# A change to a kernel

A Trainium2 kernel in Tile. Each change is traced through the code before it is run; then its result is given, and at the end why.

## The inputs

From the reference program:

~~~python
D_MODEL = 1024
BATCH = 1
SEQ = 512
DEPTH = 2
N_A = DEPTH // 2
N_B = DEPTH - N_A
MIX_W = D_MODEL
MEM_W = D_MODEL
IN_W = MIX_W + MEM_W
POOL_WINDOWS = (2, 4, 8, 16)
N_POOL = len(POOL_WINDOWS)
POOL_C = MIX_W // N_POOL
DIFF_HEADS = 4
DIFF_HD = 128
DIFF_VD = 2 * DIFF_HD
Q_BLOCK = 128
SUBLN_EPS = 1e-5
ROPE_THETA = 500000.0
ROT_DIM = DIFF_HD // 4
N_MEM = 256
MEM_HEADS = 4
MEM_HD = MEM_W // MEM_HEADS
D_FF = ((8 * D_MODEL // 3 + 255) // 256) * 256
NORM_EPS = 1e-6
kernel_name = "yoco_pool_diffattn_memory_block"
_drawn_inputs = setup_inputs
def setup_inputs(seed: int = 0) -> dict:
    key = jax.random.key(seed)
    ks = jax.random.split(key, 24)
    f32 = jnp.float32
    def nrm(k, shape, fan_in):
        return jax.random.normal(k, shape, f32) * (fan_in ** -0.5)
    def gain(k, shape):
        return 1.0 + 0.02 * jax.random.normal(k, shape, f32)
    return {
        "x": jax.random.normal(ks[0], (BATCH, SEQ, D_MODEL), f32),
        "mem": jax.random.normal(ks[1], (BATCH, N_MEM, D_MODEL), f32),
        "w_in": nrm(ks[2], (DEPTH, D_MODEL, IN_W), D_MODEL),
        "w_out": nrm(ks[3], (DEPTH, IN_W, D_MODEL), IN_W),
        "g_mix": gain(ks[4], (DEPTH, D_MODEL)),
        "g_ffn": gain(ks[5], (DEPTH, D_MODEL)),
        "w_gate": nrm(ks[6], (DEPTH, D_MODEL, D_FF), D_MODEL),
        "w_up": nrm(ks[7], (DEPTH, D_MODEL, D_FF), D_MODEL),
        "w_down": nrm(ks[8], (DEPTH, D_FF, D_MODEL), D_FF),
        "g_mem": gain(ks[9], (DEPTH, D_MODEL)),
        "w_mem_kv": nrm(ks[10], (DEPTH, D_MODEL, 2 * MEM_W), D_MODEL),
        "pool_w": nrm(ks[11], (N_A, N_POOL, POOL_C, POOL_C), POOL_C),
        "pool_scale": 1.0 + 0.1 * jax.random.normal(ks[12], (N_A, MIX_W), f32),
        "g_kv": gain(ks[13], (D_MODEL,)),
        "w_kv": nrm(ks[14], (D_MODEL, DIFF_HEADS * 2 * DIFF_HD + DIFF_HEADS * DIFF_VD), D_MODEL),
        "lam_q1": 0.1 * jax.random.normal(ks[15], (N_B, DIFF_HD), f32),
        "lam_k1": 0.1 * jax.random.normal(ks[16], (N_B, DIFF_HD), f32),
        "lam_q2": 0.1 * jax.random.normal(ks[17], (N_B, DIFF_HD), f32),
        "lam_k2": 0.1 * jax.random.normal(ks[18], (N_B, DIFF_HD), f32),
        "g_subln": gain(ks[19], (N_B, DIFF_VD)),
        "g_final": gain(ks[20], (D_MODEL,)),
    }
def setup_inputs(seed=0):
    import zlib
    import numpy as np
    out = dict(_drawn_inputs(seed))
    spreads = {}
    factors = {'g_mix': 3.506,
     'g_ffn': 2.816,
     'g_mem': 8.0,
     'g_kv': 4.97,
     'g_subln': 8.0,
     'g_final': 2.945}
    for name, (base, spread) in spreads.items():
        noise = np.random.default_rng([zlib.crc32(name.encode()), seed]).standard_normal(out[name].shape)
        drawn = base * np.exp(spread * noise) if base else spread * noise
        out[name] = __import__('jax').numpy.asarray(drawn.astype(out[name].dtype))
    for name, factor in factors.items():
        out[name] = (out[name] * factor).astype(out[name].dtype)
    return out
~~~

## The kernel

This version passes the check below.

~~~python
import math
from contextlib import ExitStack
import concourse.bass as bass
import concourse.tile as tile
from concourse import mybir
from concourse._compat import with_exitstack
F32 = mybir.dt.float32
F32R = mybir.dt.float32r
BF16 = mybir.dt.bfloat16
I32 = mybir.dt.int32
AF = mybir.ActivationFunctionType
ALU = mybir.AluOpType
AX = mybir.AxisListType
P = 128
D = 1024
S = 512
NM = 256
DFF = 2816
KD = D // P
KF = DFF // P
NT = S // P
HEADS = 4
HD = 128
WINDOWS = (2, 4, 8, 16)
NORM_EPS = 1e-6
SUBLN_EPS = 1e-5
LAMBDA_INIT = 0.8 - 0.6 * math.exp(-0.3 * 1)
G_MIX, G_FFN, G_MEM, G_KV, G_FINAL, G_POOL, G_SUB = 0, 16, 32, 48, 56, 64, 72
N_GAIN = 74
N_ACT = 54
N_TMP = 9
N_WR = 3
N_WH = 3
AHEAD = 2
R_SM = 5.0
R_T = 2.2
R_DP = 5.5
R_DS = 3.2
R_N = 2.7
R_X = 1.0
R_ROPE = 7.5
class Pace:
    def __init__(self):
        self.now, self.due = 0.0, {}
    def at(self, event, delay=0.0):
        self.due[event] = self.now + delay
    def when(self, ready):
        return ready if isinstance(ready, float) else self.due.get(ready, math.inf)
    def run(self, tasks):
        tasks = [[t, self.now] for t in tasks]
        while tasks:
            task = next((t for t in tasks if self.when(t[1]) <= self.now), None)
            if task is None:
                self.now = min(self.when(t[1]) for t in tasks)
                assert self.now < math.inf
                continue
            task[1] = self.now
            step = next(task[0], None)
            if step is None:
                tasks.remove(task)
            elif step[0] == "pe":
                self.now += step[1]
                task[1] = self.now
            elif step[0] == "rest":
                task[1] = self.now + step[1]
            elif step[0] == "need":
                task[1] = step[1]
            else:
                tasks.insert(0, [step[1], self.now])
@with_exitstack
def trunk(ctx, tc, xT, memT, w_in, w_out, w_out1, w_gate, w_up, w_down, w_mk, w_mv, pool_w, w_k, w_v,
          gains, lams, c_ident, c_mask, c_rope, c_cnt, out):
    nc = tc.nc
    V, A = nc.vector, nc.scalar
    pace = Pace()
    const = ctx.enter_context(tc.tile_pool(name="const", bufs=1))
    res = ctx.enter_context(tc.tile_pool(name="res", bufs=1))
    act = ctx.enter_context(tc.tile_pool(name="act", bufs=N_ACT))
    big = ctx.enter_context(tc.tile_pool(name="big", bufs=2))
    wr = ctx.enter_context(tc.tile_pool(name="wr", bufs=N_WR))
    wh = ctx.enter_context(tc.tile_pool(name="wh", bufs=N_WH))
    wl = ctx.enter_context(tc.tile_pool(name="wl", bufs=N_WH))
    tmp = ctx.enter_context(tc.tile_pool(name="tmp", bufs=N_TMP))
    sml = ctx.enter_context(tc.tile_pool(name="sml", bufs=8))
    st = ctx.enter_context(tc.tile_pool(name="st", bufs=2))
    ps_mm = ctx.enter_context(tc.tile_pool(name="ps_mm", bufs=4, space=bass.MemoryType.PSUM))
    ps_sc = ctx.enter_context(tc.tile_pool(name="ps_sc", bufs=2, space=bass.MemoryType.PSUM))
    ps_tr = ctx.enter_context(tc.tile_pool(name="ps_tr", bufs=2, space=bass.MemoryType.PSUM))
    def at(name="a"):
        return act.tile([P, S], F32R, tag="a", name=name)
    def bt(name="b"):
        return big.tile([P, 4, S], F32R, tag="b", name=name)
    def tt(name="t"):
        return tmp.tile([P, S], F32, tag="t", name=name)
    def mmps(name="mm"):
        return ps_mm.tile([P, S], F32, tag="mm", name=name)
    def trps(name="tr"):
        return ps_tr.tile([P, S], F32, tag="tr", name=name)
    def small(n, name):
        return sml.tile([P, n], F32, tag=f"s{n}", name=name)
    f = lambda ap: ap.bitcast(F32)
    def mm(ps, l, r, start, stop):
        tc.keep_in_program_order(nc.tensor.matmul(ps, lhsT=l, rhs=r, start=start, stop=stop))
    def tr(out, in_):
        tc.keep_in_program_order(nc.tensor.transpose(out=out, in_=in_, identity=ident))
    def group(ps, terms, first=True, last=True):
        n = len(terms)
        for i, (l, r) in enumerate(terms):
            mm(ps, l, r, first and i == 0, last and i == n - 1)
            if i % 6 == 5 or i == n - 1:
                yield "pe", (i % 6 + 1) * r.shape[-1] / 2370
    def three(whi, wlo, xhi, xlo):
        return [(whi, xhi), (whi, xlo), (wlo, xhi)]
    def split(src, hi, lo, scale=None):
        if scale is None:
            A.copy(out=hi, in_=src)
            V.tensor_tensor(out=lo, in0=src, in1=f(hi), op=ALU.subtract)
        else:
            A.activation(out=hi, in_=src, func=AF.Copy, scale=scale)
            V.scalar_tensor_tensor(out=lo, in0=src, scalar=scale, in1=f(hi), op0=ALU.mult, op1=ALU.subtract)
    plan, loaded, used = [], [], [0]
    def load_w(src, kt, cols, pieces=1):
        raw = wr.tile([P, kt, cols], F32, tag="w", name="raw")
        hi = wh.tile([P, kt, cols], F32R, tag="w", name="whi")
        lo = wl.tile([P, kt, cols], F32R, tag="w", name="wlo")
        n = kt // pieces
        for i in range(pieces):
            s = slice(i * n, (i + 1) * n)
            nc.sync.dma_start(out=raw[:, s, :], in_=src[:, s, :])
            split(raw[:, s, :], hi[:, s, :], lo[:, s, :])
        return hi, lo
    def load_to(n):
        while len(loaded) < min(n, len(plan)):
            loaded.append(load_w(*plan[len(loaded)]))
    def weights():
        used[0] += 1
        load_to(used[0] + AHEAD)
        return loaded[used[0] - 1]
    def unit(loads, go, need=None):
        plan.extend(loads)
        return go, need
    def stream(units):
        for go, need in units:
            if need is not None:
                yield "need", need
            yield from go()
    g_sb = const.tile([P, N_GAIN], F32, name="g_sb")
    nc.scalar.dma_start(out=g_sb, in_=gains)
    def gain(base, k):
        return g_sb[:, base + k:base + k + 1]
    h = [res.tile([P, S], F32, tag=f"h{k}", name=f"h{k}") for k in range(KD)]
    ident = const.tile([P, P], F32, name="ident")
    ident_b = const.tile([P, P], BF16, name="ident_b")
    ones_d = const.tile([P, 2], F32, name="ones_d")
    V.memset(ones_d, 1.0 / D)
    ones_s = const.tile([P, 2], F32, name="ones_s")
    V.memset(ones_s, 1.0 / 256)
    A.copy(out=small(2, "warm"), in_=ones_s)
    class Sums:
        def __init__(self, n=S):
            self.n, self.first, self.acc = n, None, None
        def add(self, t):
            sq = tt("sq")[:, :self.n]
            A.activation(out=sq, in_=t, func=AF.Square)
            if self.first is None:
                self.first = sq
            elif self.acc is None:
                self.acc = tt("acc")[:, :self.n]
                V.tensor_tensor(out=self.acc, in0=self.first, in1=sq, op=ALU.add)
            else:
                V.tensor_tensor(out=self.acc, in0=self.acc, in1=sq, op=ALU.add)
    def columns(acc, n, ones, eps, name, more=None):
        ps = trps("ps_st")
        for i in range(n):
            mm(ps[:, 2 * i:2 * i + 2], acc[:, i * P:(i + 1) * P], ones, True, True)
        v, t = small(n, "var"), small(n, "nt")
        y = sml.tile([P, n], F32, tag=f"r{n}", name=name)
        if more is None:
            V.tensor_scalar_add(v, ps[:, 0:2 * n:2], eps)
        else:
            V.tensor_tensor(out=v, in0=ps[:, 0:2 * n:2], in1=more, op=ALU.add)
        V.tensor_scalar(out=y.bitcast(I32), in0=v.bitcast(I32), scalar1=-0.5, scalar2=float(0x5F3759DF),
                        op0=ALU.mult, op1=ALU.add)
        for _ in range(3):
            V.tensor_tensor(out=t, in0=v, in1=y, op=ALU.mult)
            V.scalar_tensor_tensor(out=t, in0=t, scalar=-0.5, in1=y, op0=ALU.mult, op1=ALU.mult)
            V.scalar_tensor_tensor(out=y, in0=t, scalar=1.5, in1=y, op0=ALU.add, op1=ALU.mult)
        return y
    def rows(cols, n):
        ps = trps("ps_row")
        for i in range(n):
            tr(ps[:, i * P:(i + 1) * P], cols[:, i:i + 1].broadcast_to([P, P]))
        return ps[:, :n * P]
    def norm_rows(sums, n, rest, event, dst, cols=None):
        yield "rest", rest
        y = columns(sums.acc, n, ones_d, NORM_EPS, "rc")
        if cols is not None:
            V.tensor_copy(out=cols, in_=y)
        yield "pe", 0.1
        yield "rest", R_N
        A.copy(out=dst, in_=rows(y, n))
        pace.at(event, 1.0)
        yield "pe", 0.4
    class Norm:
        def __init__(self, base):
            self.base, self.xs, self.sums = base, ([], []), Sums()
        def __call__(self, k):
            x_split(self.base, k, self.xs)
            self.sums.add(h[k])
    def x_split(base, k, xs):
        a, b = at(f"xh{k}"), at(f"xl{k}")
        split(h[k], a, b, gain(base, k))
        xs[0].append(a)
        xs[1].append(b)
    def tile_of(src, kt=KD, pieces=1):
        return [(src[:, ks:min(ks + KD, kt), :], min(KD, kt - ks), P, pieces) for ks in range(0, kt, KD)]
    def proj(ps, xs, kt=KD):
        for ks in range(0, kt, KD):
            n = min(KD, kt - ks)
            whi, wlo = weights()
            terms = []
            for k in range(n):
                terms += three(whi[:, k, :], wlo[:, k, :], xs[0][ks + k], xs[1][ks + k])
            yield from group(ps, terms, ks == 0, ks + n == kt)
    m_row = const.tile([P, NM], F32, name="m_row")
    m_col = const.tile([P, NM // P], F32, name="m_col")
    mem_x, mem_k, mem_v, mem_q = {}, {}, {}, {}
    mo = {0: [], 1: []}
    def mem_load(j):
        t = tt("memraw")
        nc.sync.dma_start(out=t.rearrange("p (k m) -> p k m", k=2), in_=memT[:, 2 * j:2 * j + 2, :])
        return t
    def mem_split(l, j, raw, ms):
        a, b = at("mh"), at("ml")
        for i in range(2):
            sl = slice(i * NM, (i + 1) * NM)
            split(raw[:, sl], a[:, sl], b[:, sl], gain(G_MEM + 8 * l, 2 * j + i))
            ms[0].append(a[:, sl])
            ms[1].append(b[:, sl])
    def mem_keys(l, n, need=None, pieces=1):
        def go():
            kh, kl = at("mkh"), at("mkl")
            pss = []
            for i in range(2):
                ps = mmps("mk")
                yield from proj(ps[:, :NM], mem_x[l])
                pss.append(ps)
            yield "need", "m_row"
            for i, ps in enumerate(pss):
                sl = slice(i * NM, (i + 1) * NM)
                t = tt("mk32")
                V.tensor_tensor(out=t[:, :NM], in0=ps[:, :NM], in1=m_row, op=ALU.mult)
                split(t[:, :NM], kh[:, sl], kl[:, sl])
            mem_k[l, n] = kh, kl
            pace.at(("mk", l, n), 2.5)
        return unit(tile_of(w_mk[l, 2 * n], pieces=pieces) + tile_of(w_mk[l, 2 * n + 1]), go, need)
    def token_major(src, xs, nt, cols, store, event, need=None):
        def go():
            w = [weights() for _ in range(2)]
            x, out = xs(), []
            for t2 in range(nt // 2):
                ps = mmps("v")
                a, b = at("vh"), at("vl")
                for m in range(2):
                    t = 2 * t2 + m
                    tk = slice(t * P, (t + 1) * P)
                    o = slice(m * 256, (m + 1) * 256)
                    terms = []
                    for k in range(KD):
                        whi, wlo = w[k // 4]
                        terms += three(x[0][k][:, tk], x[1][k][:, tk], whi[:, k % 4, :], wlo[:, k % 4, :])
                    yield from group(ps[:, o], terms)
                for m in range(2):
                    t = 2 * t2 + m
                    o = slice(m * 256, (m + 1) * 256)
                    split(ps[:, o], a[:, o], b[:, o], cols[:, t:t + 1])
                out.append((a, b))
            store[event[1:]] = out
            pace.at(event, 2.0)
        return unit([(src[c], 4, 256) for c in range(2)], go, need)
    def mem_values(l, n):
        return token_major(w_mv[l, n], lambda: mem_x[l], 2, m_col, mem_v, ("mv", l, n))
    def mem_queries(l, n, xs, need=None):
        def go():
            mem_q[l, n] = []
            for i in range(2):
                ps = mmps("mq")
                yield from proj(ps, xs())
                a, b = at("mqh"), at("mql")
                split(ps, a, b)
                mem_q[l, n].append((a, b))
            pace.at(("mq", l, n), 2.0)
        return unit(tile_of(w_in[l, KD + 2 * n]) + tile_of(w_in[l, KD + 2 * n + 1]), go, need)
    def mem_chain(l, scales):
        for n in range(HEADS):
            yield "need", ("mk", l, n)
            yield "need", ("mq", l, n)
            pos, neg = scales()
            kh, kl = mem_k[l, n]
            q = mem_q[l, n]
            probs = []
            for pair in range(NT // 2):
                ps = ps_sc.tile([P, 2, NM], F32, tag="sc", name="msc")
                for j in range(2):
                    sl = slice((2 * pair + j) * P, (2 * pair + j + 1) * P)
                    terms = []
                    for i in range(2):
                        kk = slice(i * NM, (i + 1) * NM)
                        terms += three(q[i][0][:, sl], q[i][1][:, sl], kh[:, kk], kl[:, kk])
                    yield from group(ps[:, j, :], terms)
                c = slice(2 * pair, 2 * pair + 2)
                mx, sm = small(2, "mx"), small(2, "sm")
                V.tensor_reduce(out=mx, in_=ps, axis=AX.X, op=ALU.max)
                V.tensor_tensor(out=mx, in0=mx, in1=neg[:, c], op=ALU.mult)
                p = tt("mp").rearrange("p (j m) -> p j m", j=2)
                for j in range(2):
                    A.activation(out=p[:, j, :], in_=ps[:, j, :], func=AF.Exp, bias=mx[:, j:j + 1],
                                 scale=pos[:, 2 * pair + j:2 * pair + j + 1], accum_out=sm[:, j:j + 1])
                V.reciprocal(out=sm, in_=sm)
                for j in range(2):
                    V.tensor_scalar_mul(p[:, j, :], p[:, j, :], sm[:, j:j + 1])
                probs.append(p)
            pace.at(("ms", l, n))
            t = bt("mpt")
            for pair, p in enumerate(probs):
                yield "rest", (R_SM, 1.0)[pair]
                ps = trps("mtr").rearrange("p (m j t) -> p m j t", m=2, j=2)
                for m in range(2):
                    for j in range(2):
                        tr(ps[:, m, j, :], p[:, j, m * P:(m + 1) * P])
                yield "pe", 0.5
                sl = slice(pair * NM, (pair + 1) * NM)
                split(ps.rearrange("p m j t -> p m (j t)"), t[:, 0:2, sl], t[:, 2:4, sl])
            yield "rest", R_T
            yield "need", ("mv", l, n)
            (vh, vl), = mem_v[l, n]
            for i in range(2):
                ps = mmps("mo")
                terms = []
                for m in range(2):
                    sl = slice(m * 256 + i * P, m * 256 + (i + 1) * P)
                    terms += three(vh[:, sl], vl[:, sl], t[:, m, :], t[:, 2 + m, :])
                yield from group(ps, terms)
                a, b = at("moh"), at("mol")
                split(ps, a, b)
                mo[l].append((a, b))
            pace.at(("mo", l, n), 2.0)
    def out_half(src, tiles, need=None, after=None):
        def one(j):
            def go():
                t = tiles()
                ps = mmps("wo")
                yield from proj(ps, ([a for a, _ in t], [b for _, b in t]))
                V.tensor_tensor(out=h[j], in0=ps, in1=h[j], op=ALU.add)
                if after is not None:
                    after(j)
            return unit(tile_of(src[j]), go, need)
        return [one(j) for j in range(KD)]
    def out_quarter(src, tiles, need=None, after=None):
        def two(jj):
            def go():
                t = tiles()
                whi, wlo = weights()
                for i in range(2):
                    j = 2 * jj + i
                    ps = mmps("wo")
                    sl = slice(i * P, (i + 1) * P)
                    terms = []
                    for k in range(4):
                        terms += three(whi[:, k, sl], wlo[:, k, sl], *t[k])
                    yield from group(ps, terms)
                    V.tensor_tensor(out=h[j], in0=ps, in1=h[j], op=ALU.add)
                    if after is not None:
                        after(j)
            return unit([(src[jj], 4, 256)], go, need)
        return [two(jj) for jj in range(KD // 2)]
    def ffn_up(l, norm, rb, hid):
        stock = []
        def one(j):
            def go():
                if j == 0:
                    big_h, big_l = bt("hidh"), bt("hidl")
                    for i in range(4):
                        stock.append((big_h[:, i, :], big_l[:, i, :]))
                pg, pu = mmps("gate"), mmps("up")
                yield from proj(pg, norm.xs)
                if j > 0:
                    t1 = gate(pg)
                yield from proj(pu, norm.xs)
                if j == 0:
                    yield "need", ("rbf", l)
                    t1 = gate(pg)
                t2 = tt("t2")
                V.tensor_tensor(out=t2, in0=pu, in1=rb[l], op=ALU.mult)
                V.tensor_tensor(out=t2, in0=t1, in1=t2, op=ALU.mult)
                a, b = stock[j] if j < 4 else (at("hh"), at("hl"))
                split(t2, a, b)
                hid[0].append(a)
                hid[1].append(b)
            return unit(tile_of(w_gate[l, j]) + tile_of(w_up[l, j]), go)
        def gate(pg):
            t1 = tt("t1")
            V.tensor_tensor(out=t1, in0=pg, in1=rb[l], op=ALU.mult)
            A.activation(out=t1, in_=t1, func=AF.Silu)
            return t1
        return [one(j) for j in range(KF)]
    def ffn_down(l, hid, after, n_tiles=KD):
        def one(j):
            def go():
                ps = mmps("down")
                yield from proj(ps, hid, KF)
                V.tensor_tensor(out=h[j], in0=ps, in1=h[j], op=ALU.add)
                after(j)
            return unit(tile_of(w_down[l, j], KF), go)
        return [one(j) for j in range(n_tiles)]
    mix0 = {}
    zs = {}
    cnt = const.tile([P, 16], F32, name="cnt")
    def pool_in(g):
        w = WINDOWS[g]
        def go():
            pss = []
            if g == order[0]:
                yield "need", "x"
            for i in range(2):
                ps = mmps("z")
                yield from proj(ps, norm0.xs)
                pss.append(ps)
            yield "need", "rb0"
            zs[g] = []
            for ps in pss:
                u = tt("u")
                V.tensor_tensor(out=u, in0=ps, in1=rb0, op=ALU.mult)
                s, d = u, 1
                while d < w:
                    n = tt("win")
                    V.tensor_tensor(out=n[:, d:], in0=s[:, d:], in1=s[:, :S - d], op=ALU.add)
                    A.copy(out=n[:, :d], in_=s[:, :d])
                    s, d = n, 2 * d
                o = tt("pooled")
                V.scalar_tensor_tensor(out=o[:, w:], in0=s[:, w:], scalar=1.0 / w, in1=u[:, w:],
                                       op0=ALU.mult, op1=ALU.subtract)
                V.tensor_tensor(out=o[:, :w], in0=s[:, :w], in1=cnt[:, :w], op=ALU.mult)
                V.tensor_tensor(out=o[:, :w], in0=o[:, :w], in1=u[:, :w], op=ALU.subtract)
                a, b = at("ph"), at("pl")
                split(o, a, b)
                zs[g].append((a, b))
            pace.at(("z", g), 5.0)
        return unit(tile_of(w_in[0, 2 * g]) + tile_of(w_in[0, 2 * g + 1]), go)
    def pool_out(g):
        def go():
            whi, wlo = weights()
            mix0[g] = []
            for e in range(2):
                ps = mmps("py")
                sl = slice(e * P, (e + 1) * P)
                terms = []
                for c in range(2):
                    terms += three(whi[:, c, sl], wlo[:, c, sl], *zs[g][c])
                yield from group(ps, terms)
                a, b = at("mixh"), at("mixl")
                split(ps, a, b, gain(G_POOL, 2 * g + e))
                mix0[g].append((a, b))
        return unit([(pool_w[g], 2, 2 * P)], go, ("z", g))
    diff_q, diff_k, diff_v = {}, {}, {}
    mix1 = []
    rope = const.tile([64, 2, S], F32, name="rope")
    swap = [(i + 16) % 32 for i in range(32)]
    scale = HD ** -0.5
    def roped(srcs, rb=None):
        ts = []
        for ps in srcs:
            t = tt("r32")
            if rb is None:
                A.copy(out=t, in_=ps)
            else:
                V.tensor_tensor(out=t, in0=ps, in1=rb, op=ALU.mult)
            ts.append(t)
        g, r = tt("rg"), tt("rs")
        A.copy(out=g[:32, :], in_=ts[0][:32, :])
        A.copy(out=g[32:64, :], in_=ts[1][32:64, :])
        V.stream_shuffle(out=r[:64, :], in_=g[:64, :], mask=swap)
        V.tensor_tensor(out=r[:64, :], in0=r[:64, :], in1=rope[:, 1, :], op=ALU.mult)
        V.tensor_tensor(out=g[:64, :], in0=g[:64, :], in1=rope[:, 0, :], op=ALU.mult)
        out = []
        for c, t in enumerate(ts):
            sl = slice(32 * c, 32 * c + 32)
            V.tensor_tensor(out=t[sl, :], in0=g[sl, :], in1=r[sl, :], op=ALU.add)
            a, b = at("rh"), at("rl")
            split(t, a, b)
            out.append((a, b))
        return out
    def diff_qk(src, n, xs, store, event, rb=None, need=None):
        def go():
            pss = []
            for c in range(2):
                ps = mmps("qk")
                yield from proj(ps, xs())
                pss.append(ps)
            store[n] = roped(pss, rb)
            pace.at((event, n), R_ROPE)
        return unit(tile_of(src[2 * n]) + tile_of(src[2 * n + 1]), go, need)
    def diff_values(n):
        return token_major(w_v[n], lambda: xk, NT, rc1, diff_v, ("dv", n))
    def diff_scores(n, probs, s0):
        yield "need", ("dk", n)
        yield "need", ("dq", n)
        for i in range(NT):
            w_ = (i + 1) * P
            w = max(w_, 256)
            qs = slice(i * P, (i + 1) * P)
            mx, s1 = small(2, "dmx"), small(1, "s1")
            pr = []
            for c in range(2):
                ps = ps_sc.tile([P, S], F32, tag="sc", name="dsc")
                (qh, ql), (kh, kl) = diff_q[n][c], diff_k[n][c]
                for z, (l_, r_) in enumerate(three(qh[:, qs], ql[:, qs], kh[:, :w], kl[:, :w])):
                    mm(ps[:, :w], l_, r_, z == 0, False)
                mm(ps[:, i * P:w_], ident_b, mask_b, False, True)
                yield "pe", 3 * w / 2370 + 0.06
                V.tensor_reduce(out=mx[:, c:c + 1], in_=ps[:, :w_], axis=AX.X, op=ALU.max)
                V.tensor_tensor(out=mx[:, c:c + 1], in0=mx[:, c:c + 1], in1=neg1[:, 1, i:i + 1], op=ALU.mult)
                p = tt("dp")
                A.activation(out=p[:, :w_], in_=ps[:, :w_], func=AF.Exp, bias=mx[:, c:c + 1],
                             scale=pos1[:, 1, i:i + 1], accum_out=s0[:, i:i + 1] if c == 0 else s1)
                pr.append(p)
            V.reciprocal(out=s1, in_=s1)
            V.scalar_tensor_tensor(out=s1, in0=s1, scalar=neg_lam, in1=s0[:, i:i + 1], op0=ALU.mult, op1=ALU.mult)
            V.scalar_tensor_tensor(out=pr[0][:, :w_], in0=pr[1][:, :w_], scalar=s1, in1=pr[0][:, :w_],
                                   op0=ALU.mult, op1=ALU.add)
            probs.append(pr[0])
            pace.at(("dp", n, i), R_DP)
            if i == 0:
                pace.at(("ds", n))
            yield "rest", R_DS
    def diff_chain():
        for n in range(HEADS):
            s0, probs = small(NT, "s0"), []
            yield "spawn", diff_scores(n, probs, s0)
            yield "need", ("ds", n)
            ah, al = bt("ath"), bt("atl")
            V.memset(f(ah[:, 3, 256:384]), 0.0)
            V.memset(f(al[:, 3, 256:384]), 0.0)
            for i in range(NT):
                yield "need", ("dp", n, i)
                ps = trps("dtr").rearrange("p (j t) -> p j t", j=NT)
                for j in range(i + 1):
                    tr(ps[:, j, :], probs[i][:, j * P:(j + 1) * P])
                yield "pe", 0.11 * (i + 1)
                sl = slice(i * P, (i + 1) * P)
                split(ps[:, :i + 1, :], ah[:, :i + 1, sl], al[:, :i + 1, sl])
            yield "rest", R_T
            yield "need", ("dv", n)
            v = diff_v[n,]
            o32, sq = [], []
            for e in range(2):
                ps = mmps("do")
                for j in range(NT):
                    lo_ = min(j * P, 256)
                    vh, vl = v[j // 2]
                    col = slice((j % 2) * 256 + e * P, (j % 2) * 256 + (e + 1) * P)
                    yield from group(ps[:, lo_:], three(vh[:, col], vl[:, col], ah[:, j, lo_:], al[:, j, lo_:]),
                                     j == 0, j == NT - 1)
                o = tt("o32")
                A.copy(out=o, in_=ps)
                s = tt("osq")
                A.activation(out=s, in_=o, func=AF.Square)
                o32.append(o)
                sq.append(s)
            V.tensor_tensor(out=sq[0], in0=sq[0], in1=sq[1], op=ALU.add)
            yield "spawn", sub_norm(n, o32, sq[0], s0)
    def sub_norm(n, o32, acc, s0):
        yield "rest", 3.0
        e0 = small(NT, "e0")
        V.scalar_tensor_tensor(out=e0, in0=s0, scalar=SUBLN_EPS, in1=s0, op0=ALU.mult, op1=ALU.mult)
        y = columns(acc, NT, ones_s, None, "rco", more=e0)
        yield "pe", 0.1
        yield "rest", R_N
        ro = rows(y, NT)
        yield "pe", 0.4
        for e in range(2):
            V.scalar_tensor_tensor(out=o32[e], in0=o32[e], scalar=g_sub[:, e:e + 1], in1=ro, op0=ALU.mult, op1=ALU.mult)
            a, b = at("dh"), at("dl")
            split(o32[e], a, b)
            mix1.append((a, b))
        pace.at(("mix", n), 3.0)
    norm0, norm1, xk = Norm(G_MIX), Norm(G_MIX + 8), ([], [])
    norm_f = [Norm(G_FFN), Norm(G_FFN + 8)]
    rbf = {}
    hids = [([], []), ([], [])]
    half = [Sums(NM) for _ in range(2)]
    rb0 = st.tile([P, S], F32, tag="rb", name="rb0")
    x0, x1 = lambda: norm0.xs, lambda: norm1.xs
    order = (3, 2, 1, 0)
    first = [mem_keys(0, 0, pieces=2), mem_keys(0, 1), mem_values(0, 0), pool_in(3)]
    for i in range(1, 4):
        first += [pool_in(order[i]), pool_out(order[i - 1])]
    first += [mem_queries(0, 0, x0), pool_out(order[3]), mem_values(0, 1)]
    for n in range(1, HEADS):
        if n > 1:
            first += [mem_keys(0, n, ("ms", 0, n - 1))]
        first += [mem_queries(0, n, x0, ("ms", 0, n - 1))]
        if n > 1:
            first += [mem_values(0, n)]
    first += out_half(w_out[0], lambda: [t for g in range(4) for t in mix0[g]])
    first += out_half(w_out[1], lambda: mo[0], ("mo", 0, 3), norm_f[0])
    feed0 = ffn_up(0, norm_f[0], rbf, hids[0]) + ffn_down(0, hids[0], norm1)
    rc1 = const.tile([P, NT], F32, name="rc1")
    rb1 = st.tile([P, S], F32, tag="rb", name="rb1")
    def resplit():
        yield "need", ("dq", 3)
        for k in range(KD):
            x_split(G_KV, k, xk)
            yield "rest", R_X
        pace.at("xk")
    second = [mem_queries(1, 0, x1), mem_keys(1, 0), mem_values(1, 0), diff_qk(w_in[1], 0, x1, diff_q, "dq")]
    for n in (1, 2):
        second += [mem_keys(1, n, ("ms", 1, n - 1)), mem_queries(1, n, x1), mem_values(1, n),
                   diff_qk(w_in[1], n, x1, diff_q, "dq")]
    second += [mem_queries(1, 3, x1, ("ms", 1, 2)), diff_qk(w_in[1], 3, x1, diff_q, "dq"),
               mem_keys(1, 3), mem_values(1, 3),
               diff_qk(w_k, 0, lambda: xk, diff_k, "dk", rb1, "xk"), diff_values(0)]
    second += out_half(w_out[2], lambda: mo[1], ("mo", 1, 3))
    for n in range(1, HEADS):
        second += [diff_qk(w_k, n, lambda: xk, diff_k, "dk", rb1, ("ds", n - 1)), diff_values(n)]
    second += out_quarter(w_out1[0], lambda: mix1[:4], ("mix", 1))
    second += out_quarter(w_out1[1], lambda: mix1[4:], ("mix", 3), norm_f[1])
    def after(j):
        for i in range(2):
            half[i].add(h[j][:, i * NM:(i + 1) * NM])
    def finish(i, y):
        sl = slice(i * NM, (i + 1) * NM)
        rf = rows(y, NM // P)
        for kk in range(KD // 2):
            o = tt("out").rearrange("p (k m) -> p k m", k=2)
            for c in range(2):
                k = 2 * kk + c
                V.scalar_tensor_tensor(out=o[:, c, :], in0=h[k][:, sl], scalar=gain(G_FINAL, k), in1=rf,
                                       op0=ALU.mult, op1=ALU.mult)
            nc.sync.dma_start(out=out[:, 2 * kk:2 * kk + 2, sl], in_=o)
    def final(i):
        yield "rest", 2.5
        y = columns(half[i].acc, NM // P, ones_d, NORM_EPS, "rf")
        yield "pe", 0.1
        yield "rest", R_N
        finish(i, y)
    def last_tile():
        w = [weights() for _ in range(3)]
        terms = []
        for k in range(KF):
            whi, wlo = w[k // KD]
            terms += three(whi[:, k % KD, :], wlo[:, k % KD, :], hids[1][0][k], hids[1][1][k])
        for i in range(2):
            sl = slice(i * NM, (i + 1) * NM)
            ps = mmps("down")
            yield from group(ps[:, :NM], [(l_, r_[:, sl]) for l_, r_ in terms])
            V.tensor_tensor(out=h[KD - 1][:, sl], in0=ps[:, :NM], in1=h[KD - 1][:, sl], op=ALU.add)
            half[i].add(h[KD - 1][:, sl])
            yield "spawn", final(i)
    feed1 = ffn_up(1, norm_f[1], rbf, hids[1]) + ffn_down(1, hids[1], after, KD - 1)
    feed1 += [unit(tile_of(w_down[1, KD - 1], KF), last_tile)]
    raw, ms0 = [], ([], [])
    for j in range(KD // 2):
        raw.append(mem_load(j))
        mem_split(0, j, raw[j], ms0)
        if j == 0:
            load_to(1)
    mem_x[0] = ms0
    load_to(2)
    nc.sync.dma_start(out=ident, in_=c_ident)
    m_sums = Sums(NM)
    for k in range(KD):
        m_sums.add(raw[k // 2][:, (k % 2) * NM:(k % 2 + 1) * NM])
    def x_in():
        for k in range(KD):
            if k in (0, 4):
                load_to(3 + k // 4)
            nc.sync.dma_start(out=h[k], in_=xT[:, k, :])
        yield "need", "m_row"
        load_to(5)
        for k in range(KD):
            x_split(G_MIX, k, norm0.xs)
        pace.at("x")
        load_to(6)
        for k in range(KD):
            norm0.sums.add(h[k])
        pace.at("xx")
        yield "spawn", norm_rows(norm0.sums, NT, 7.0, "rb0", rb0, rc0)
    nc.sync.dma_start(out=cnt, in_=c_cnt)
    lam_in = tt("lam_in").rearrange("p (a b) -> p a b", a=4)
    nc.sync.dma_start(out=lam_in, in_=lams.broadcast_to([P, 4, HD]))
    nc.sync.dma_start(out=rope, in_=c_rope)
    mask32 = tt("mask32")
    nc.sync.dma_start(out=mask32[:, :P], in_=c_mask)
    mask_b = const.tile([P, P], BF16, name="mask_b")
    rc0 = const.tile([P, NT], F32, name="rc0")
    pos0, neg0 = const.tile([P, NT], F32, name="pos0"), const.tile([P, NT], F32, name="neg0")
    def scales0():
        V.tensor_scalar_mul(pos0, rc0, 1.0 / 16)
        V.tensor_scalar_mul(neg0, rc0, -1.0 / 16)
        return pos0, neg0
    V.tensor_copy(out=ident_b, in_=ident)
    V.tensor_copy(out=mask_b, in_=mask32[:, :P])
    lp = tt("lp")[:, :2 * HD].rearrange("p (a b) -> p a b", a=2)
    V.tensor_tensor(out=lp, in0=lam_in[:, 0:4:2, :], in1=lam_in[:, 1:4:2, :], op=ALU.mult)
    ls = const.tile([P, 2], F32, name="ls")
    V.tensor_reduce(out=ls, in_=lp, axis=AX.X, op=ALU.add)
    A.activation(out=ls, in_=ls, func=AF.Exp)
    neg_lam = const.tile([P, 1], F32, name="neg_lam")
    V.scalar_tensor_tensor(out=neg_lam, in0=ls[:, 1:2], scalar=-LAMBDA_INIT, in1=ls[:, 0:1], op0=ALU.add, op1=ALU.subtract)
    g_sub = const.tile([P, 2], F32, name="g_sub")
    V.tensor_scalar_mul(g_sub, g_sb[:, G_SUB:G_SUB + 2], 1.0 - LAMBDA_INIT)
    pace.run([norm_rows(m_sums, NM // P, 7.0, "m_row", m_row, m_col), x_in(),
              mem_chain(0, scales0), stream(first)])
    rbf[0] = st.tile([P, S], F32, tag="rb", name="rbf0")
    pace.run([norm_rows(norm_f[0].sums, NT, 4.0, ("rbf", 0), rbf[0]), stream(feed0)])
    mem_x[1] = [], []
    for j in range(KD // 2):
        mem_split(1, j, mem_load(j), mem_x[1])
    pos1 = const.tile([P, 2, NT], F32, name="pos1")
    neg1 = const.tile([P, 2, NT], F32, name="neg1")
    made = []
    def scales1():
        if not made:
            for i, s in enumerate((1.0 / 16, scale)):
                V.tensor_scalar_mul(pos1[:, i, :], rc1, s)
                V.tensor_scalar_mul(neg1[:, i, :], rc1, -s)
            made.append(1)
        return pos1[:, 0, :], neg1[:, 0, :]
    pace.run([norm_rows(norm1.sums, NT, 4.0, "rb1", rb1, rc1), mem_chain(1, scales1), diff_chain(), resplit(), stream(second)])
    rbf[1] = st.tile([P, S], F32, tag="rb", name="rbf1")
    pace.run([norm_rows(norm_f[1].sums, NT, 4.0, ("rbf", 1), rbf[1]), stream(feed1)])
def _constants():
    import numpy as np
    ident = np.eye(P, dtype=np.float32)
    mask = np.where(np.arange(P)[None, :] <= np.arange(P)[:, None], 0.0, -1e30).astype(np.float32)
    rot = HD // 4
    inv = np.power(np.float32(500000.0), -np.arange(0, rot, 2, dtype=np.float32) / np.float32(rot)).astype(np.float32)
    ang = (np.arange(S, dtype=np.float32)[:, None] * inv[None, :]).astype(np.float32)
    c, s = np.cos(ang).T, np.sin(ang).T
    rope = np.stack([np.concatenate([c, c] * 2), np.concatenate([-s, s] * 2)], axis=1).astype(np.float32)
    cnt = np.broadcast_to((1.0 / np.arange(1, 17)).astype(np.float32), (P, 16))
    return {"c_ident": ident, "c_mask": mask, "c_rope": rope, "c_cnt": cnt}
def _laid_out(i):
    import numpy as np
    a = {k: np.asarray(v) for k, v in i.items()}
    def feature(x):
        return x.T.reshape(-1, P, x.shape[0]).transpose(1, 0, 2)
    def blocks(w, cols=P):
        *lead, k, n = w.shape
        w = w.reshape(*lead, k // P, P, n // cols, cols)
        m = len(lead)
        return w.transpose(*range(m), m + 2, m + 1, m, m + 3)
    def wide(w, kt, cols):
        *lead, k, n = w.shape
        m = len(lead)
        w = w.reshape(*lead, k // (kt * P), kt, P, n // cols, cols)
        return w.transpose(*range(m), m + 3, m, m + 2, m + 1, m + 4)
    def moved(w):
        w = w.reshape(w.shape[0], HEADS, 2, 4, HD // 4)
        return np.concatenate([w[:, :, :1], w[:, :, 1:, [1, 0, 2, 3]]], axis=2).reshape(w.shape[0], -1)
    w_in = np.stack([a["w_in"][0], np.concatenate([moved(a["w_in"][1][:, :D]), a["w_in"][1][:, D:]], axis=1)])
    w_out = a["w_out"].reshape(2, 2, D, D)
    g = np.concatenate(
        [a[n].reshape(-1, P).T for n in ("g_mix", "g_ffn", "g_mem", "g_kv", "g_final", "pool_scale", "g_subln")], axis=1
    )
    return {
        "xT": feature(a["x"][0]),
        "memT": feature(a["mem"][0]),
        "w_in": blocks(w_in),
        "w_out": blocks(np.stack([w_out[0, 0], w_out[0, 1], w_out[1, 1]])),
        "w_out1": wide(w_out[1, 0], 4, 2 * P).swapaxes(0, 1),
        "w_gate": blocks(a["w_gate"]),
        "w_up": blocks(a["w_up"]),
        "w_down": blocks(a["w_down"]),
        "w_mk": blocks(a["w_mem_kv"][:, :, :D]),
        "w_mv": wide(a["w_mem_kv"][:, :, D:], 4, 2 * P),
        "pool_w": a["pool_w"][0].reshape(4, 2, P, 2 * P).transpose(0, 2, 1, 3),
        "w_k": blocks(moved(a["w_kv"][:, :D])),
        "w_v": wide(a["w_kv"][:, D:], 4, 2 * P),
        "gains": g,
        "lams": np.stack([a[n][0] for n in ("lam_q1", "lam_k1", "lam_q2", "lam_k2")])[None],
    }
def kernel(**inputs):
    import numpy as _np
    import concourse.bacc as _bacc
    from concourse.bass_utils import run_bass_kernel_spmd as _run
    nc = _bacc.Bacc("TRN2", target_bir_lowering=False, num_devices=1)
    arrays, args = {}, []
    for name, v in {**_laid_out(inputs), **_constants()}.items():
        v = _np.ascontiguousarray(v)
        arrays[f"in_{name}"] = v
        args.append(nc.dram_tensor(f"in_{name}", v.shape, mybir.dt.from_np(v.dtype), kind="ExternalInput").ap())
    out = nc.dram_tensor("out_0", (P, KD, S), F32, kind="ExternalOutput").ap()
    with tile.TileContext(nc) as tc:
        trunk(tc, *args, out)
    r = _run(nc, [arrays], core_ids=[0])
    got = _np.asarray(r.results[0]["out_0"])
    return _np.ascontiguousarray(got.transpose(2, 1, 0).reshape(1, S, D))
~~~

## The check

Each version is built for the chip and then run in the instruction-level simulator with its race detector on. The run must end, and the outputs must be finite and agree with the reference within bounds. A version can fail by a data race, a semaphore race, a deadlock, NaN or inf, wrong values, a read of memory that it has not written, or a refusal by the build. The simulator fills memory that was never written with NaN and refuses most reads of bytes that still belong to an earlier tile. Tile gives a tile its slot at its first write; tiles of one tag take their slots in the order in which the code first writes them, while other ready work may be reordered; a deadlock over slots is found when the kernel is built.

## Change 1, to the kernel above

~~~diff
--- before.py
+++ after.py
@@ -39,6 +39,11 @@
 R_N = 2.7
 R_X = 1.0
 R_ROPE = 7.5
+R_M = 8.0
+R_F = 1.6
+R_Q = 8.0
+R_K = 0.7
+R_0 = 7.0
 class Pace:
     def __init__(self):
         self.now, self.due = 0.0, {}
@@ -242,9 +247,11 @@
             kh, kl = at("mkh"), at("mkl")
             pss = []
             for i in range(2):
-                ps = mmps("mk")
+                ps = mmps("mk") if l or n else ps_sc.tile([P, S], F32, tag="sc", name="mk")
                 yield from proj(ps[:, :NM], mem_x[l])
                 pss.append(ps)
+            yield "spawn", leave(pss, kh, kl)
+        def leave(pss, kh, kl):
             yield "need", "m_row"
             for i, ps in enumerate(pss):
                 sl = slice(i * NM, (i + 1) * NM)
@@ -254,7 +261,7 @@
             mem_k[l, n] = kh, kl
             pace.at(("mk", l, n), 2.5)
         return unit(tile_of(w_mk[l, 2 * n], pieces=pieces) + tile_of(w_mk[l, 2 * n + 1]), go, need)
-    def token_major(src, xs, nt, cols, store, event, need=None):
+    def token_major(src, xs, nt, cols, store, event, after):
         def go():
             w = [weights() for _ in range(2)]
             x, out = xs(), []
@@ -270,16 +277,21 @@
                         whi, wlo = w[k // 4]
                         terms += three(x[0][k][:, tk], x[1][k][:, tk], whi[:, k % 4, :], wlo[:, k % 4, :])
                     yield from group(ps[:, o], terms)
-                for m in range(2):
-                    t = 2 * t2 + m
-                    o = slice(m * 256, (m + 1) * 256)
-                    split(ps[:, o], a[:, o], b[:, o], cols[:, t:t + 1])
                 out.append((a, b))
-            store[event[1:]] = out
-            pace.at(event, 2.0)
-        return unit([(src[c], 4, 256) for c in range(2)], go, need)
+                yield "spawn", leave(ps, t2, out)
+        def leave(ps, t2, out):
+            yield "need", after
+            a, b = out[t2]
+            for m in range(2):
+                t = 2 * t2 + m
+                o = slice(m * 256, (m + 1) * 256)
+                split(ps[:, o], a[:, o], b[:, o], cols[:, t:t + 1])
+            if t2 == nt // 2 - 1:
+                store[event[1:]] = out
+                pace.at(event, 2.0)
+        return unit([(src[c], 4, 256) for c in range(2)], go)
     def mem_values(l, n):
-        return token_major(w_mv[l, n], lambda: mem_x[l], 2, m_col, mem_v, ("mv", l, n))
+        return token_major(w_mv[l, n], lambda: mem_x[l], 2, m_col, mem_v, ("mv", l, n), "m_row")
     def mem_queries(l, n, xs, need=None):
         def go():
             mem_q[l, n] = []
@@ -384,25 +396,24 @@
                         stock.append((big_h[:, i, :], big_l[:, i, :]))
                 pg, pu = mmps("gate"), mmps("up")
                 yield from proj(pg, norm.xs)
-                if j > 0:
-                    t1 = gate(pg)
+                t1 = tt("t1")
+                yield "spawn", gate(pg, t1)
                 yield from proj(pu, norm.xs)
-                if j == 0:
-                    yield "need", ("rbf", l)
-                    t1 = gate(pg)
+                a, b = stock[j] if j < 4 else (at("hh"), at("hl"))
+                hid[0].append(a)
+                hid[1].append(b)
+                yield "spawn", leave(pu, t1, a, b)
+            def leave(pu, t1, a, b):
+                yield "need", ("rbf", l)
                 t2 = tt("t2")
                 V.tensor_tensor(out=t2, in0=pu, in1=rb[l], op=ALU.mult)
                 V.tensor_tensor(out=t2, in0=t1, in1=t2, op=ALU.mult)
-                a, b = stock[j] if j < 4 else (at("hh"), at("hl"))
                 split(t2, a, b)
-                hid[0].append(a)
-                hid[1].append(b)
             return unit(tile_of(w_gate[l, j]) + tile_of(w_up[l, j]), go)
-        def gate(pg):
-            t1 = tt("t1")
+        def gate(pg, t1):
+            yield "need", ("rbf", l)
             V.tensor_tensor(out=t1, in0=pg, in1=rb[l], op=ALU.mult)
             A.activation(out=t1, in_=t1, func=AF.Silu)
-            return t1
         return [one(j) for j in range(KF)]
     def ffn_down(l, hid, after, n_tiles=KD):
         def one(j):
@@ -426,6 +437,8 @@
                 ps = mmps("z")
                 yield from proj(ps, norm0.xs)
                 pss.append(ps)
+            yield "spawn", leave(pss)
+        def leave(pss):
             yield "need", "rb0"
             zs[g] = []
             for ps in pss:
@@ -501,7 +514,7 @@
             pace.at((event, n), R_ROPE)
         return unit(tile_of(src[2 * n]) + tile_of(src[2 * n + 1]), go, need)
     def diff_values(n):
-        return token_major(w_v[n], lambda: xk, NT, rc1, diff_v, ("dv", n))
+        return token_major(w_v[n], lambda: xk, NT, rc1, diff_v, ("dv", n), "rb1")
     def diff_scores(n, probs, s0):
         yield "need", ("dk", n)
         yield "need", ("dq", n)
@@ -631,15 +644,12 @@
     def finish(i, y):
         sl = slice(i * NM, (i + 1) * NM)
         rf = rows(y, NM // P)
-        for kk in range(KD // 2):
-            o = tt("out").rearrange("p (k m) -> p k m", k=2)
-            for c in range(2):
-                k = 2 * kk + c
-                V.scalar_tensor_tensor(out=o[:, c, :], in0=h[k][:, sl], scalar=gain(G_FINAL, k), in1=rf,
-                                       op0=ALU.mult, op1=ALU.mult)
-            nc.sync.dma_start(out=out[:, 2 * kk:2 * kk + 2, sl], in_=o)
+        for k in range(KD):
+            o = tt("out")[:, :NM]
+            V.scalar_tensor_tensor(out=o, in0=h[k][:, sl], scalar=gain(G_FINAL, k), in1=rf, op0=ALU.mult, op1=ALU.mult)
+            nc.sync.dma_start(out=out[:, k, sl], in_=o)
     def final(i):
-        yield "rest", 2.5
+        yield "rest", R_F
         y = columns(half[i].acc, NM // P, ones_d, NORM_EPS, "rf")
         yield "pe", 0.1
         yield "rest", R_N
@@ -669,49 +679,48 @@
     load_to(2)
     nc.sync.dma_start(out=ident, in_=c_ident)
     m_sums = Sums(NM)
-    for k in range(KD):
-        m_sums.add(raw[k // 2][:, (k % 2) * NM:(k % 2 + 1) * NM])
+    mask_b = const.tile([P, P], BF16, name="mask_b")
+    neg_lam = const.tile([P, 1], F32, name="neg_lam")
+    g_sub = const.tile([P, 2], F32, name="g_sub")
     def x_in():
         for k in range(KD):
             if k in (0, 4):
                 load_to(3 + k // 4)
             nc.sync.dma_start(out=h[k], in_=xT[:, k, :])
-        yield "need", "m_row"
-        load_to(5)
-        for k in range(KD):
             x_split(G_MIX, k, norm0.xs)
         pace.at("x")
         load_to(6)
         for k in range(KD):
+            m_sums.add(raw[k // 2][:, (k % 2) * NM:(k % 2 + 1) * NM])
+        yield "spawn", norm_rows(m_sums, NM // P, R_M, "m_row", m_row, m_col)
+        yield "rest", R_Q
+        for k in range(KD):
             norm0.sums.add(h[k])
-        pace.at("xx")
-        yield "spawn", norm_rows(norm0.sums, NT, 7.0, "rb0", rb0, rc0)
-    nc.sync.dma_start(out=cnt, in_=c_cnt)
-    lam_in = tt("lam_in").rearrange("p (a b) -> p a b", a=4)
-    nc.sync.dma_start(out=lam_in, in_=lams.broadcast_to([P, 4, HD]))
-    nc.sync.dma_start(out=rope, in_=c_rope)
-    mask32 = tt("mask32")
-    nc.sync.dma_start(out=mask32[:, :P], in_=c_mask)
-    mask_b = const.tile([P, P], BF16, name="mask_b")
+            yield "rest", R_K
+        yield "spawn", norm_rows(norm0.sums, NT, R_0, "rb0", rb0, rc0)
+        yield "rest", 20.0
+        nc.sync.dma_start(out=cnt, in_=c_cnt)
+        lam_in = tt("lam_in").rearrange("p (a b) -> p a b", a=4)
+        nc.sync.dma_start(out=lam_in, in_=lams.broadcast_to([P, 4, HD]))
+        nc.sync.dma_start(out=rope, in_=c_rope)
+        mask32 = tt("mask32")
+        nc.sync.dma_start(out=mask32[:, :P], in_=c_mask)
+        V.tensor_copy(out=ident_b, in_=ident)
+        V.tensor_copy(out=mask_b, in_=mask32[:, :P])
+        lp = tt("lp")[:, :2 * HD].rearrange("p (a b) -> p a b", a=2)
+        V.tensor_tensor(out=lp, in0=lam_in[:, 0:4:2, :], in1=lam_in[:, 1:4:2, :], op=ALU.mult)
+        ls = const.tile([P, 2], F32, name="ls")
+        V.tensor_reduce(out=ls, in_=lp, axis=AX.X, op=ALU.add)
+        A.activation(out=ls, in_=ls, func=AF.Exp)
+        V.scalar_tensor_tensor(out=neg_lam, in0=ls[:, 1:2], scalar=-LAMBDA_INIT, in1=ls[:, 0:1], op0=ALU.add, op1=ALU.subtract)
+        V.tensor_scalar_mul(g_sub, g_sb[:, G_SUB:G_SUB + 2], 1.0 - LAMBDA_INIT)
     rc0 = const.tile([P, NT], F32, name="rc0")
     pos0, neg0 = const.tile([P, NT], F32, name="pos0"), const.tile([P, NT], F32, name="neg0")
     def scales0():
         V.tensor_scalar_mul(pos0, rc0, 1.0 / 16)
         V.tensor_scalar_mul(neg0, rc0, -1.0 / 16)
         return pos0, neg0
-    V.tensor_copy(out=ident_b, in_=ident)
-    V.tensor_copy(out=mask_b, in_=mask32[:, :P])
-    lp = tt("lp")[:, :2 * HD].rearrange("p (a b) -> p a b", a=2)
-    V.tensor_tensor(out=lp, in0=lam_in[:, 0:4:2, :], in1=lam_in[:, 1:4:2, :], op=ALU.mult)
-    ls = const.tile([P, 2], F32, name="ls")
-    V.tensor_reduce(out=ls, in_=lp, axis=AX.X, op=ALU.add)
-    A.activation(out=ls, in_=ls, func=AF.Exp)
-    neg_lam = const.tile([P, 1], F32, name="neg_lam")
-    V.scalar_tensor_tensor(out=neg_lam, in0=ls[:, 1:2], scalar=-LAMBDA_INIT, in1=ls[:, 0:1], op0=ALU.add, op1=ALU.subtract)
-    g_sub = const.tile([P, 2], F32, name="g_sub")
-    V.tensor_scalar_mul(g_sub, g_sb[:, G_SUB:G_SUB + 2], 1.0 - LAMBDA_INIT)
-    pace.run([norm_rows(m_sums, NM // P, 7.0, "m_row", m_row, m_col), x_in(),
-              mem_chain(0, scales0), stream(first)])
+    pace.run([x_in(), mem_chain(0, scales0), stream(first)])
     rbf[0] = st.tile([P, S], F32, tag="rb", name="rbf0")
     pace.run([norm_rows(norm_f[0].sums, NT, 4.0, ("rbf", 0), rbf[0]), stream(feed0)])
     mem_x[1] = [], []
~~~

### Trace

**Step 1. Hunks in order.**
- New constants: `R_M=8.0, R_F=1.6, R_Q=8.0, R_K=0.7, R_0=7.0`.
- `mem_keys`: the pair (0,0) takes PSUM from `ps_sc` tag `sc`, and the evacuation moves to spawned `leave`.
- `token_major`: evacuation moves to spawned `leave`, gated on `after`; the `need` argument goes.
- `mem_values` passes `"m_row"`.
- `ffn_up`: `gate` and `leave` are spawned, gated on `("rbf", l)`; `t1` comes from tag `t` before its first write.
- `pool_in`: evacuation is spawned, gated on `"rb0"`.
- `diff_values` passes `"rb1"`.
- `finish`: one [P,256] tile and one DMA per k.
- `final`: the rest becomes `R_F`.
- Prologue: the m_sums adds, the `cnt`, `lam_in`, `rope` and mask DMAs, and the constant arithmetic all move into `x_in`. The m_row `norm_rows` is spawned there.

**Step 2. `Pace` mechanics.** `run` picks the first ready task. A spawned task goes to index 0 with the current time, so it runs before its parent resumes. "pe" advances `now`. Emission order is therefore computable by hand, and it is the program order from which dependencies are traced.

**Step 3. `x_in` at time 0.** With no yield before the first spawn, it emits the h DMAs, 8 `x_split` calls, `load_to(3)`, `load_to(4)`, `load_to(6)` and the eight m_sums adds. Does the early `load_to(6)` close a slot cycle? Three `wh` slots exist. Load 3 waits for the matmuls of load 0, load 4 for those of load 1, load 5 for those of load 2. Those matmuls are the first on TensorE, read only `mem_x[0]` and loads 0 to 2, and write `ps_sc` or `ps_mm` banks that nothing holds. Raw slots 3 to 5 wait only for splits 0 to 2. Even an ACT stuck in order at load 5's copy is freed by load 2's matmuls, so there is no cycle.

**Step 4. Tag `t`, 9 slots.** Four `memraw` tiles are live, then `sq0`, `sq1` and `acc` make seven; later squares reuse freed slots. It fits.

**Step 5. m_row timing.** `norm_rows` rests until 8. The stream spends 24*256/2370 = 2.6 per memory projection, so 8 falls inside load 3's matmuls, and `columns` is emitted there into a `ps_tr` bank. Its input squares depend at most on earlier PE work. `rows` follows at about 11 and m_row is due at about 12. `ident` is loaded before `pace.run`, so the transposes have their operand.

**Step 6. PSUM for the first units.** `mk` (0,0) takes two `sc` banks, `mk` (0,1) two `mm` banks, `v` a third, and the first `z` a fourth. The second `z` needs a `mk` bank, which is freed by a `leave` emitted at about 12, behind PE work already issued. It closes. `msc` tiles come only after `("mk",0,0)`, when the `sc` banks have readers emitted.

**Step 7. `x_in` after the m_row spawn.** `yield "rest", R_Q` holds it to 8. Eight `yield "rest", R_K` take at least 5.6, so the sums end at T >= 13.6; PE granularity of 0.65 may stretch each rest, giving T of about 14 to 19. Then `norm_rows(..., R_0, "rb0", rb0, rc0)` is spawned, and `yield "rest", 20.0` follows. Only after it comes `nc.sync.dma_start(out=cnt, in_=c_cnt)`. That DMA is emitted at T+20, no earlier than 33.6.

**Step 8. Who reads `cnt` first?** `leave` in `pool_in` has `V.tensor_tensor(out=o[:, :w], in0=s[:, :w], in1=cnt[:, :w], ...)`. The stream timeline is: keys (0,0) to 5.2, keys (0,1) to 10.4, values (0,0) to 15.6, and `pool_in(3)` adds 2*24*512/2370 = 10.4, ending near 26 (26.6 with the small norm additions). Its `need "x"` was met at time 0. `leave(pss)` is spawned there and needs `"rb0"`.

**Step 9. When is rb0 due?** From T: rest 7.0, 0.1 PE, rest 2.7, delay 1.0, so T+10.8. Each wake can overshoot by at most one PE chunk, 6*512/2370 = 1.3, so about T+14 at the latest. `leave` for g=3 is emitted at max(26.6, about T+14) plus one chunk. The `cnt` DMA is at T+20, with T >= 13.6. Does any schedule put the DMA first? With T=13.6 it is 28 against 33.6; with T=19 it is about 34 against 39. The read comes first in both.

**Step 10. Could anything else order them?** No event names the load: `leave` needs only `"rb0"`. The removed line that wrote `cnt` ahead of `pace.run` is replaced only by the late one. `cnt` is a `const` tile, bufs=1, with no other writer. A read traced before the write has no producer to wait for; the later DMA can only become a write after that read. So the first trip (w=16, both `pss`) reads `cnt[:, :16]` unwritten.

**Step 11. The other moved constants.** `mask_b`, `ident_b`, `neg_lam`, `g_sub` and `rope` are read only in the third `pace.run`, after `x_in` has ended. They close.

**Step 12. `ffn_up`.** `gate(pg, t1)` for j=0 waits until rbf is due at about 8 to 10, within the `pu` projection (5.2 to 10.4). Four `mm` banks suffice. The last `leave` runs at once at index 0, before `ffn_down` reads `hid`. Clean.

**Step 13. `token_major` with nt=4.** If both leaves waited, t2=1 would run first and set the event with delay 2.0; t2=0 is ready at the same time and is emitted before that delay passes. It closes.

**Step 14. `finish`.** The tile is [P,256] and `out[:, k, sl]` has the same shape. All eight k are covered for both halves.

**Step 15. Weighing.** The slot and bank changes hold. The fault is the deterministic read of `cnt` before its only write, caused by the 20.0 rest. The forecast is a refusal for reading memory never written; NaN in `pooled` would be its consequence if that read were let through.

Verdict before the run: it reads memory that it has not written, or goes out of bounds (chance of passing: 5 in 100).

### Result

The version read memory that it had not written, or went out of bounds.

~~~text
RuntimeError: Attempt to read data for sbuf tensor cnt_114 (id: 22) accessed memory that's uninitialized
~~~

## Trying a fix

Steps 7 to 10 found this fault: the message's `cnt_114` is the const tile `cnt`, whose only load follows the rest of 20.0, behind the `pool_in` reads released by `"rb0"`. The load must be emitted before the `norm_rows` that sets that event is spawned.

~~~diff
--- before.py
+++ after.py
@@ -698,7 +698,7 @@
             norm0.sums.add(h[k])
             yield "rest", R_K
+        nc.sync.dma_start(out=cnt, in_=c_cnt)
         yield "spawn", norm_rows(norm0.sums, NT, R_0, "rb0", rb0, rc0)
         yield "rest", 20.0
-        nc.sync.dma_start(out=cnt, in_=c_cnt)
         lam_in = tt("lam_in").rearrange("p (a b) -> p a b", a=4)
         nc.sync.dma_start(out=lam_in, in_=lams.broadcast_to([P, 4, HD]))
~~~

Only the spawned `norm_rows` sets `"rb0"`, and every read of `cnt` follows that event, so each read is now traced after the load whatever the paces. The DMA takes no rotating slot; weight loads ahead of it on the queue depend on earlier splits and matmuls, none of which reads `cnt`. The other moved constants are read only in the third `pace.run`. A fault hidden in the spawned evacuations is the remaining risk, and a small one. Chance of passing: 89 in 100.

The patched version passed the check.

The run confirms that with `cnt` loaded before the spawn of `norm_rows` the patched version passes; it was not run on a chip. The patch cures the fault and keeps the rest of 20.0 for the other moved loads, giving up only the late load of `cnt`. Its place just after `load_to(6)` in `x_in` would also precede every read. The text before the run says that the load must come before the spawn, which is stricter than needed: between the spawn and the rest of 20.0 it would also be emitted before every read, because the spawned `norm_rows` first rests for `R_0` and sets `"rb0"` only later. No run tested the change's other hunks alone.

## Why change 1 failed

Tile takes dependencies from the history of accesses in the order in which the code emits them, so a read depends on a write only if the write is emitted first. A `pace` event only holds back emission: it secures what any task has emitted before the event is set, as `x_in` emits the load in the patch before `norm_rows` sets `"rb0"`. The original kernel emitted the load ahead of `pace.run`. By the code, a chip would be harmed too: pooled columns below w would use stale bytes; that case is not run.

The trace in hindsight. Steps 7 to 10 decided it, and they hold in substance. Step 9 prints 28 for T = 13.6, but its own formula, T + 14 plus one chunk of 1.3, gives 28.9; the order against 33.6 is the same. Steps 1 and 14 give the tile in `finish` as [P,256]; `tt` makes it [P, S], and [P,256] is the view that the code takes of it. The message confirms the tensor and the unwritten read; it prints no emission times. The patched version differs from the failing one only in where that load is emitted, so its pass shows that the early weight loads, the spawned evacuations and the `ffn_up` change together pass the check. It does not test the slot and bank arguments one by one.

To carry over. When a constant's load is moved into a generator that rests, compute when the load and its first reader are emitted, and check that the load comes first. A `need` event of the reader secures that order whatever the paces only if the load is always emitted before the event is set.
